# A change to a kernel

A Trainium2 kernel in raw Bass. Each change is traced through the code before it is run; then its result is given, and at the end why.

## The inputs

From the reference program:

~~~python
D_MODEL = 1024
BATCH = 1
SEQ = 256
DEPTH = 2
EXPAND = 2
D_INNER = EXPAND * D_MODEL
N_MEM = 256
EPS = 1e-6
NEG = -1e30
BIG = 1e30
POOL_WINDOWS = (2, 4, 8, 16)
POOL_WIDTH = 3 * D_INNER // 8
POOL_GROUP = POOL_WIDTH // len(POOL_WINDOWS)
RET_HEADS = 4
RET_DK = 128
RET_DV = 192
RET_CHUNK = 128
ROPE_BASE = 10000.0
MEM_HEADS = 4
MEM_DH = 128
MEM_WIDTH = MEM_HEADS * MEM_DH
NSA_HEADS = 12
NSA_KV = 2
NSA_HPG = NSA_HEADS // NSA_KV
NSA_DH = 128
CMP_BLOCK = 32
CMP_STRIDE = 16
CMP_HIDDEN = 256
SLC_BLOCK = 64
SLC_TOPK = 8
WINDOW = 512
NSA_QBLOCK = 32
REL_BUCKETS = 32
REL_MAX_DIST = 128
EVEN_SPLITS = (POOL_WIDTH, RET_HEADS * RET_DK, RET_HEADS * RET_DK, RET_HEADS * RET_DV, MEM_WIDTH, D_INNER)
ODD_SPLITS = (NSA_HEADS * NSA_DH,) + (NSA_KV * NSA_DH,) * 6 + (3 * NSA_HEADS, MEM_WIDTH, D_INNER)
EVEN_COLS = sum(EVEN_SPLITS)
ODD_COLS = sum(ODD_SPLITS)
GRID_W = 64
NA_HEADS = 8
NA_HEAD_DIM = 64
NA_WIN_ROWS = 8
NA_WIN_COLS = 16
MLA_HEADS = 8
MLA_Q_RANK = 384
def setup_inputs(seed=0):
    out = dict(first_inputs(seed))
    for name, value in second_inputs(seed + 1).items():
        if name != "x":
            out[name + "_2"] = value
    return out
def setup_inputs(seed=0):
    import zlib
    import numpy as np
    out = dict(_drawn_inputs(seed))
    spreads = {}
    factors = {'mem_norm_g': 8.0,
     'od_cmp_pe': 3.039,
     'od_cmp_b1': 8.0,
     'norm_mix_2': 7.392,
     'na_rpb_2': 6.171,
     'mla_q_norm_2': 8.0,
     'mla_kv_norm_2': 8.0,
     'norm_moe_2': 3.784,
     'norm_ple_2': 178.154,
     'norm_final_2': 181.211}
    for name, (base, spread) in spreads.items():
        noise = np.random.default_rng([zlib.crc32(name.encode()), seed]).standard_normal(out[name].shape)
        drawn = base * np.exp(spread * noise) if base else spread * noise
        out[name] = __import__('jax').numpy.asarray(drawn.astype(out[name].dtype))
    for name, factor in factors.items():
        out[name] = (out[name] * factor).astype(out[name].dtype)
    return out
~~~

## The kernel

This version passes the check below. Parts that the changes do not touch are left out, as marked.

~~~python
from contextlib import ExitStack
import itertools
import numpy as np
import concourse.bass as bass
from concourse import mybir
ALU = mybir.AluOpType
ACT = mybir.ActivationFunctionType
F32 = mybir.dt.float32
AX = mybir.AxisListType.X
P = 128
T = 256
TT = T // P
D = 1024
KC = D // P
EPS = 1e-6
NEG = -1e30
RING = 12
SLOT = 2048
RH, RDK, RDV = 4, 128, 192
# ... lines 20 to 29 left out
NAH, NAD = 8, 64
NADR, NADC = 15, 31
GRIDW = 64
MLH, MLN, MLR, MLV = 8, 64, 32, 64
QR, KVR = 384, 256
LATC = (QR + KVR + MLR) // 3
NE, CAP = 16, 32
BATCH = 4
NBIAS = 5 * NADC + GRIDW
# ... lines 39 to 41 left out
def const_arrays():
    i = np.arange(P)
    cols = [np.eye(P, dtype=np.float32)]
    at = {"ident": (0, P)}
    def put(name, a):
        a = np.asarray(a, np.float32).reshape(P, -1)
        at[name] = (sum(c.shape[1] for c in cols), a.shape[1])
# ... lines 49 to 69 left out
    put("quad", np.tile(np.eye(32), (4, 1)))
# ... lines 71 to 77 left out
    big = 16 + (np.log(np.maximum(n, 1).astype(np.float32) / 16) / np.log(128 / 16) * 16).astype(np.int32)
# ... lines 79 to 86 left out
        self.eng, self.sem, self.base, self.n, self.saved = eng, sem, 0, 0, []
# ... lines 88 to 98 left out
class Ring:
    def __init__(self):
        self.n, self.extra, self.saved = 0, 0, []
    def next(self):
        n = self.n
        self.n += 1
        return n % RING, n // RING + 1 + self.extra, n
# ... lines 106 to 113 left out
def attention(heads, fill, s="S", t="T", v="V"):
    fill = list(fill)
    take = lambda: [fill.pop(0)] if fill else []
# ... lines 117 to 124 left out
    take = lambda: [fill.pop(0)] if fill else []
# ... lines 126 to 161 left out
PLE_G = proj("pg", 0, 1, 2, 3)
# ... lines 163 to 165 left out
def task_at(l, name, i):
# ... lines 167 to 172 left out
    for m in range(l + 1):
        used += sum((n + m) % PBANKS == b for n in range(len(LAYER_TASKS) if m < l else k))
# ... lines 175 to 178 left out
OUT_BANK = {0: 4, 1: 0, 2: 4}
OUT_CHUNKS = {0: [12, 14, 6, 8, 10, 0, 2, 4], 1: [12, 14, 0, 2, 4, 6, 8, 10], 2: [0, 2, 4, 6]}
POOL_ORDER = (2, 1, 0)
# ... lines 182 to 188 stand in the diff
        n = SHARE.get(name, 1)
        return [(name, i // n)] if i % n == 0 else []
    if entry[0] == "out":
        return [("out", entry[1], i) for i in range(len(OUT_ROWS[entry[1]]))]
    if entry[0] == "cmp":
        return [("cmp1", i) for i in range(8)]
    if entry[0] == "cmpO":
# ... lines 196 to 199 left out
MOE_UNITS = 12
PLE_UNITS = [u for e in PLE_G for u in units_of(e)]
def slots_of(units, start=0):
    at = {}
    for u in units:
        at[u] = start
        start += 1 + (u[0] in SPLIT)
    return at, start
# ... lines 208 to 214 stand in the diff
EARLY = [("nav", 0), ("nav", 1)]
SPLIT_LAYER = [u for u in LAYER_UNITS + PLE_UNITS if u[0] in SPLIT and u not in HEADS]
AHEAD = 3
def with_outs(plan):
    out = []
    for e in plan:
# ... lines 221 to 238 left out
def with_splits(plan, at):
    plan = with_outs(plan)
    def unit_of(e):
        if e[0] == "proj":
            return e[1], e[2] // SHARE.get(e[1], 1)
        return ("out", *e[1:]) if e[0] == "outu" else ("cmp1", 7)
    tasks = [k for k, e in enumerate(plan) if e[0] in ("proj", "cmp", "outu")]
# ... lines 246 to 252 stand in the diff
                if high - at[unit_of(plan[tasks[m]])] > RING - 1:
                    break
                where = tasks[m] + 1 if m == n - 1 else tasks[m + 1]
            put.setdefault(where, []).append(("split", *unit))
    out = []
    for k, e in enumerate(plan):
        out += put.get(k, []) + [e]
# ... lines 260 to 280 left out
for _h in range(NH - 1):
    ODD_PLAN_V.insert(ODD_PLAN_V.index(("NS", _h)) + 1, ("NF", _h))
_k = ODD_PLAN_V.index(("NS", NH - 1))
ODD_PLAN_V[_k - 1:_k + 1] = [("NS", NH - 1), _w[2], ("NF", NH - 1)]
ODD_PE = list(ODD)
for _h in range(NH - 1):
    _k = ODD_PE.index(("NT", _h))
    assert ODD_PE[_k + 1] == ("NS", _h + 1)
    ODD_PE[_k:_k + 2] = [("NS", _h + 1), ("NT", _h)]
# ... lines 290 to 295 stand in the diff
LAYER_PLAN[_k:_k] = _late
LAST = (4, 4, 2)
def build(nc, a, out, at):
    ctx = ExitStack()
    with ctx:
        def sem(name):
            return ctx.enter_context(nc.semaphore(name))
        start = (nc.sbuf_base + 31) // 32 * 32
        ring = ctx.enter_context(nc.sbuf_tensor("ring", [P, RING * SLOT], F32))
        WORDS = 28500
        big = ctx.enter_context(nc.sbuf_tensor("big", [P, WORDS], F32))
        R32 = mybir.dt.float32r
        ring_r = nc.alloc_sbuf_tensor_at("ring_r", [P, RING * SLOT], R32, offset=start)
        big_r = nc.alloc_sbuf_tensor_at("big_r", [P, WORDS], R32, offset=start + 4 * RING * SLOT)
# ... lines 310 to 314 left out
        def take(words):
            top[0] += words
            assert top[0] <= WORDS, top[0]
            return top[0] - words
        def view(off, rows, *dims, start=0):
            n = int(np.prod(dims))
            v = big[start:start + rows, off:off + n]
            if len(dims) == 1:
                return v
            names = "abcd"[:len(dims)]
            return v.rearrange(f"p ({' '.join(names)}) -> p {' '.join(names)}",
                               **{c: d for c, d in zip(names, dims)})
# ... lines 327 to 372 left out
        on = view(u_at, P, TT, RH * RDV)
# ... lines 374 to 392 left out
        S_W = 528
# ... lines 394 to 408 left out
        yb = view(sx_at, P, TT, D)
        top[0] = memT_at
        na_at = take(3072)
        naq, nak, nav = (view(na_at + 1024 * i, P, *d) for i, d in enumerate([(4, T), (4, T), (TT, 512)]))
        mlT = view(na_at, P, 4, T)
        B_at = take(4096)
        B = view(B_at, P, NAH, TT, T)
        KT, QT = view(B_at, MLN + MLR, MLH, T), view(B_at + 2048, MLN + MLR, MLH, T)
        F_at = take(NAH * NBIAS)
        Fb = view(F_at, P, NAH, NBIAS)
        Q = view(F_at, P, TT, MLH, MLN + MLR)
# ... lines 420 to 426 stand in the diff
        rw = view(rw_at, P, KC, NE)
        gm = view(take(KC), P, KC)
        ptile = view(G_at + 16 * T, P, TT, T)
        b_S, b_pT = view(u_at, P, 2, TT, T), view(u_at + 1024, P, 2, TT, T)
        xg = view(th_at, P, KC, BATCH, CAP)
# ... lines 432 to 460 left out
        spare_in = [sem(f"spare_in{i}") for i in range(SPARES)]
        units_in = [sem(f"unit_in{s}") for s in range(RING)]
        begun = sem("weights_begun")
# ... lines 464 to 471 left out
        probs_ready, pT_psum, pT_ready, pv_done, pv_read = (
            sem(n) for n in ("probs_ready", "pT_psum", "pT_ready", "pv_done", "pv_read"))
# ... lines 474 to 493 left out
                "slots", "gathered", "xg", "combine_psum", "combine", "up", "tanh", "act", "hT_psum", "hT", "down",
                "out", "scattered", "x"))
        ple_pT, ple_pTs = sem("ple_pT_psum"), sem("ple_pT")
# ... lines 497 to 502 stand in the diff
        def done(eng, ins, s, n):
            ins.then_inc(s, 1)
            eng.wait_ge(s, n)
        waited = sem("waited")
        def stand(eng):
            eng.sem_inc(waited, 1)
# ... lines 509 to 513 left out
        def wait_evicted(eng, l, name, i):
            _, b, n = task_at(l, name, i)
# ... lines 516 to 520 left out
        def slot_at(l, unit, second=False):
# ... lines 522 to 546 left out
        def slot_words(s, n, words=ring):
            return words[:, s * SLOT:s * SLOT + n]
        def split_norm(l, j):
            return j - 1 if l is None else 2 + j // 2 + 2 * l
        def att_at(l, h):
            return h if l is None else 2 * MH + h + l * (NAH + MLH)
        def norm_at(l, j):
            return j if l is None else 4 + j + 3 * l
        def normT_at(l, j):
            return j if l is None else 3 + j + 3 * l
        def rows_at(l, j):
# ... lines 558 to 563 stand in the diff
                "o_gate": lambda i: (P, 2 * i)}
        GATES = [t for t in FIRST_TASKS if t[0] in G_OF]
        block = ctx.enter_context(nc.Block())
        @block.sync
        def _(sp):
# ... lines 569 to 587 left out
            def load(src, rows, *dims, split=False):
# ... lines 589 to 591 left out
                sp.dma_start(slot_view(s, rows, *dims), src).then_inc(units_in[s], 16)
# ... lines 593 to 635 left out
            def tall_l(m, l, n, c0, cols, r0=0, rows=None, split=False):
                rows = rows or n
                load(rows_of(m, l, n, r0, rows, c0, cols).rearrange("(k p) c -> p k c", p=P), P, rows // P, cols,
                     split=split)
            def deep(m, row, per):
# ... lines 641 to 647 left out
                sp.dma_start(ring[:, s * SLOT:s * SLOT + per * D], src).then_inc(units_in[s], 16)
            def half_rows(m, row, h):
# ... lines 650 to 653 left out
                sp.dma_start(ring[:, s * SLOT:s * SLOT + 4 * D], src).then_inc(units_in[s], 16)
            def deep_half(m, row, h):
# ... lines 656 to 658 left out
                sp.dma_start(ring[:, s * SLOT:s * SLOT + 2 * D], src[:, 2 * D * h:2 * D * (h + 1)]).then_inc(units_in[s], 16)
            for l in range(LAYERS):
                for unit in LAYER_UNITS:
                    name, i = unit[0], unit[1]
                    if name == "lat":
                        tall_l(a["w_in_2"], l, D, l_off[name] + LATC * i, LATC, split=True)
                    elif name in l_off:
                        tall_l(a["w_in_2"], l, D, l_off[name] + 256 * i, 256, split=True)
                    elif name == "wq":
                        tall_l(a["mla_wq_up_2"], l, QR, 384 * i, 384)
                    elif name == "wkv":
                        tall_l(a["mla_wkv_up_2"], l, KVR, 512 * i, 512)
# ... lines 671 to 677 stand in the diff
                ups = [a["moe_w1_2"], a["moe_w3_2"]]
                def spare(i):
                    row = first + (i // 2) * D
# ... lines 681 to 697 left out
                sp.wait_ge(pv_read, att_at(l, NAH + MLH))
# ... lines 699 to 705 left out
                half_rows(ups[0], first + D, 0)
                sp.wait_ge(rt_psum, TT * (l + 1))
                spare(3)
                half_rows(ups[1], first + D, 0)
# ... lines 710 to 715 stand in the diff
                        expert((l * NE + BATCH + q) * D + b * (BATCH * D), q == BATCH - 1)
                    w.leave(NE // BATCH - 1)
                for name, i in PLE_UNITS:
                    tall_l(a["ple_gate_w_2"], l, D, 256 * i, 256, split=True)
# ... lines 720 to 727 left out
        def _(pe):
            mm = nc.tensor.matmul
            w = Ring()
            class Unit:
                before = 1
                def __init__(s, l=None, split=None, slots=1, late=False):
                    s.slot, rnd, _ = w.next()
                    s.low = None
                    if slots > 1:
                        pe.wait_ge(units_in[s.slot], 16 * rnd)
                        for _ in range(slots - 1):
                            pe.sem_inc(units_in[w.next()[0]], 16)
                    elif split:
                        if split in HEADS:
                            s.low = (heads_low, HEADS.index(split) + 1 + l * len(HEADS))
                        else:
                            s.low = (lo_ready, split_at(l, split) + 1)
                        s.high, rnd, _ = w.next()
                        if late:
                            pe.wait_ge(units_in[s.high], 16 * rnd)
                        else:
                            pe.wait_ge(*s.low)
                    else:
                        pe.wait_ge(units_in[s.slot], 16 * rnd)
                    s.first, s.step = True, Unit.before
                    Unit.before = 2 if split else slots
                def at(s, rows, *dims):
                    v = ring[0:rows, s.slot * SLOT:s.slot * SLOT + int(np.prod(dims))]
                    return v.rearrange("p (a b) -> p a b", a=dims[0])
                def parts(s, n):
                    return [slot_words(x_, KC * n, ring_r).rearrange("p (a b) -> p a b", a=KC) for x_ in (s.slot, s.high)]
                def hold(s):
                    s.first = False
                    return s
                def release(s):
                    s.first, s.step = True, 2
                    return s
                def mark(s, ins):
                    if s.first:
                        if s.step:
                            ins.then_inc(begun, s.step)
                        s.first = False
                    return ins
            class Spare(Unit):
# ... lines 772 to 775 left out
                def at(s, rows, *dims):
                    return s.words
            unit = [None]
# ... lines 779 to 818 left out
            def feat(bank, n, src, k_n, chunks=2, wv=None):
                width = n // chunks
                for c in range(chunks):
                    cols = slice(c * width, (c + 1) * width)
                    for k in range(k_n):
                        if src is uT or isinstance(src, list):
                            lo, hi = unit[0].parts(n)
                            rh, rl = (uTh_r, uT_r) if src is uT else src
                            wh, wl, xh, xl = hi[:, k, cols], lo[:, k, cols], rh[:, k, :], rl[:, k, :]
# ... lines 828 to 834 left out
            def tok(bank, n, src, k_n, wv=None):
                for t in range(TT):
                    toks = slice(t * P, (t + 1) * P)
                    for k in range(k_n):
                        if src is uT or isinstance(src, list):
                            lo, hi = unit[0].parts(n)
                            rh, rl = (uTh_r, uT_r) if src is uT else src
                            wh, wl, xh, xl = hi[:, k, :], lo[:, k, :], rh[:, k, toks], rl[:, k, toks]
# ... lines 843 to 849 left out
            def pool_chunk(dst, c, wv):
                b, q = c - c % 3, 4 * (c // 3)
                even, odd = [(b, q), (b + 1, q + 1)], [(b + 1, q + 2), (b + 2, q + 3)]
                for r0, r1, pairs, c0 in {0: [(0, P, even, 0)], 1: [(0, 64, even, P), (64, P, odd, 0)],
                                          2: [(0, P, odd, 64)]}[c % 3]:
                    ins = product(dst[r0:r1], [(wv[:, k, c0:c0 + r1 - r0], pooled[:, n, :]) for k, n in pairs], True, True)
                return ins
# ... lines 857 to 863 stand in the diff
                if name == "e_mk":
                    ins = feat(bank, 256, memT, KC)
                elif name == "e_mv":
                    ins = tok(bank, 256, memT, KC)
# ... lines 868 to 879 left out
                elif name == "pool":
                    pe.wait_ge(pooled_ready, 3)
                    wv = U.at(P, 6, RDV)
                    for c in range(2):
                        ins = pool_chunk(bank[:, c * T:(c + 1) * T], 2 * i + c, wv)
                elif name == "wq":
                    if i == 0:
                        pe.wait_ge(ln_ready, 4 * l + 3)
                    wv = U.at(P, 3, 384)
# ... lines 889 to 891 left out
                elif name == "wkv":
                    wv = U.at(P, 2, 512)
                    if i % 3 < 2:
                        for kk in range(2):
                            for hh in range(2):
                                c0 = (2 * (i % 3) + hh) * P
                                ins = U.mark(mm(bank[hh * MLN:(hh + 1) * MLN, 0:T], wv[:, kk, c0:c0 + MLN],
                                                lnkv[:, kk, :], start=kk == 0, stop=kk == 1))
                    else:
                        for t in range(TT):
                            for kk in range(2):
# ... lines 903 to 916 stand in the diff
                elif name == "pg":
                    ins = tok(bank, 256, uT, KC)
                else:
# ... lines 920 to 942 left out
            def pair_scores(l, h, i):
                if h == 0:
                    pe.wait_ge(exp_done, 2 * i)
                    wait_evicted(pe, l, "naq", 0), wait_evicted(pe, l, "nak", 0)
                else:
                    pe.wait_ge(negmax, i)
                if h == NAH // 2:
                    wait_evicted(pe, l, "naq", 1), wait_evicted(pe, l, "nak", 1)
# ... lines 951 to 966 left out
            def values(h, i, kind):
                pe.wait_ge(pT_ready, i + 1)
                if i >= 1:
                    pe.wait_ge(pv_read, i)
                if h % 2 == 0:
                    wait_evicted(pe, None, kind + "_mv", h // 2)
                for kt in range(TT):
                    v = (e_mv if kind == "e" else o_mv)[:, kt, h * P:(h + 1) * P]
                    pt = (e_pT if kind == "e" else o_pT)[:, h % 2, kt, :]
                    ins = mm(banks[7][:, (h % 2) * T:(h % 2 + 1) * T], v, pt, start=kt == 0, stop=kt == TT - 1)
                ins.then_inc(pv_done, 1)
            def pair_values(h, i, kind):
                pe.wait_ge(pT_ready, i + 2)
                pe.wait_ge(pv_read, i)
                if kind == "na" and h == 0:
                    wait_evicted(pe, l, "nav", 0), wait_evicted(pe, l, "nav", 1)
# ... lines 983 to 1022 left out
            def out_proj(l, j):
# ... lines 1024 to 1027 left out
                if j == 1:
# ... lines 1029 to 1032 left out
                    pe.wait_ge(pv_read, 2 * MH)
                    pe.wait_ge(n_read, NH)
                if j == 2:
                    pe.wait_ge(exp_done, 2 * att_at(l, NAH + MLH))
                    pe.wait_ge(pv_read, att_at(l, NAH + MLH))
                n, late = len(OUT_ROWS[j]), LAST[j]
                def tile(U, i, t):
# ... lines 1040 to 1046 left out
                    for kk, term, half in order:
                        gh, gl_ = g_high(j, c)[0:rows, kk, toks], G_r[0:rows, c + kk, toks]
                        g, wv = ((gh, wh), (gh, wl), (gl_, wh))[term]
# ... lines 1050 to 1056 left out
                for i in range(n):
# ... lines 1058 to 1061 left out
                    U = Unit(l, ("out", j, i))
# ... lines 1063 to 1097 left out
            def tile_product(bank, c0, U, l, j, t, fresh, chunk_waits):
                lo, hi = U.parts(256)
# ... lines 1100 to 1108 left out
            def tile_rest(bank, c0, U, t):
                lo, hi = U.parts(256)
                pe.wait_ge(*U.low)
# ... lines 1112 to 1115 left out
            def wait_bank(l, name, i):
                _, b, n = task_at(l, name, i)
                pe.wait_ge(evict[b], n - 1)
                return banks[b]
            def values_start(l):
                held = []
                for t in range(TT):
                    if t:
                        rows_T(l, 0, 1)
                    for i in range(2):
                        if t == 0:
                            held.append(Unit(l, ("nav", i), late=True))
                            bank = wait_bank(l, "nav", i)
# ... lines 1129 to 1140 left out
            def embed_gates(l):
                held = []
                def part(t, n):
                    bank = wait_bank(l, "pg", 2 * t + n // 2) if n % 2 == 0 else bank_of(l, "pg", 2 * t + n // 2)
# ... lines 1145 to 1152 left out
                    ins = tile_rest(bank_of(l, "pg", 2 * t + n // 2), (n % 2) * T, held[n], t)
# ... lines 1154 to 1172 left out
            for j, plan in enumerate((EVEN, ODD_PE)):
                kind = "eo"[j]
                P_, _ = (e_P, e_pT) if j == 0 else (o_P, o_pT)
                for entry in plan:
# ... lines 1177 to 1190 left out
                    elif what == "bias":
                        pe.wait_ge(table_in, 32)
                        pe.wait_ge(setup_sb, 2)
                        mm(banks[3][0:NH, :], table, hot, start=True, stop=True).then_inc(setup_psum, 1)
# ... lines 1195 to 1223 left out
                    elif what == "RO":
                        pe.wait_ge(r_att, h + 1)
                        if h == 0:
                            pe.wait_ge(pv_read, MH)
# ... lines 1228 to 1247 left out
                    elif what == "cmp":
                        pe.wait_ge(exp_done, 4 * MH)
                        pe.wait_ge(pT_ready, 2 * MH)
                        pe.wait_ge(pv_read, 2 * MH)
                        for kv in range(2):
                            pe.wait_ge(c_x, kv + 1)
                            for part in range(4):
                                U = Unit()
                                wv = U.at(P, KC, 256)
# ... lines 1257 to 1269 left out
                    elif what == "cmpO":
                        wait_evicted(pe, None, "o_gl", 0)
# ... lines 1272 to 1274 left out
                        U = Unit()
                        wv = U.at(P, 4, P)
# ... lines 1277 to 1309 left out
            for l in range(LAYERS):
                values_start(l)
                for entry in LAYER[2:]:
# ... lines 1313 to 1325 left out
                    elif what == "LN":
                        pe.wait_ge(lat_ready, 4 * (l + 1))
                        pe.wait_ge(krr_ready, l + 1)
                        pe.wait_ge(exp_done, 2 * att_at(l, NAH))
                        pe.wait_ge(pT_ready, att_at(l, NAH))
# ... lines 1331 to 1392 left out
                keep_after(1).then_inc(begun, Unit.before)
# ... lines 1394 to 1407 left out
                def batch(b):
# ... lines 1409 to 1412 left out
                    for k in range(KC):
                        for t in range(TT):
                            ins = mm(banks[4 + 2 * (k // 4)][:, (k % 4) * P:(k % 4 + 1) * P], u[:, t, k * P:(k + 1) * P],
                                     onehot[:, t].rearrange("p q s -> p (q s)"), start=t == 0, stop=t == TT - 1)
                        if k % 4 == 3:
                            ins.then_inc(gathered, 1)
                    for q in range(BATCH):
                        m = l * NE + b * BATCH + q
                        for up in range(2):
                            for part in range(2):
                                if q == 0 and up == 0:
                                    pe.wait_ge(xg_ready, 2 * g4 + part + 1)
                                if isinstance(b, int):
                                    U = Spare(l, 2 * q + up) if part and q < 2 else Unit(slots=2)
                                    wv = U.at(P, 4, D)
                                elif part == 0:
                                    U = Unit(slots=4)
                                    wv = U.at(P, 8, D)
                                else:
                                    wv = wv[:, 4:8, :]
# ... lines 1433 to 1455 left out
                        for part in range(2):
                            halves = q == BATCH - 1 and part == 1
                            for n in range(2):
                                if halves or n == 0:
                                    U = Unit(slots=1 if halves else 2)
                                    wv = U.at(P, 2 if halves else 4, D)
                                for half in range(2):
                                    for r in range(2):
                                        c, f = 32 * (2 * half + r), P * part + 32 * (2 * n + r)
                                        ins = U.mark(mm(banks[4][c:c + 32, :], hT[:, f:f + 32],
                                                        wv[:, r if halves else 2 * n + r, half * 512:(half + 1) * 512],
# ... lines 1467 to 1469 left out
                        for t in range(TT):
                            for half in range(2):
                                mm(banks[2 * t + half][:, :], comb[64 * half:64 * half + 64, t * P:(t + 1) * P],
# ... lines 1473 to 1478 stand in the diff
                    w.leave(NE // BATCH - 1)
                embed_gates(l)
        @block.scalar
        def _(act):
            A = nc.scalar.activation
            act.dma_start(big[:, con_at:con_at + ncon], a["consts"]).then_inc(consts_in, 16)
# ... lines 1485 to 1493 left out
            def tile_ss(t, src, sums=ss):
                A(u[:, t, :], src, ACT.Square, accum_out=sums[:, t:t + 1]).then_inc(norm_ss[t], 1)
            def tile_scale(l, j, t, src):
                act.wait_ge(norm_rstd[t], norm_at(l, j) + 1)
                A(u[:, t, :], src, ACT.Copy, scale=rstd[:, t:t + 1]).then_inc(u_ready[t], 1)
            def split(l, *unit):
                s0, rnd, _ = slot_at(l, unit)
                s1, _, free = slot_at(l, unit, True)
                act.wait_ge(units_in[s0], 16 * rnd)
# ... lines 1503 to 1505 left out
                A(slot_words(s1, n, ring_r)[0:r], slot_words(s0, n)[0:r], ACT.Copy).then_inc(units_in[s1], 16)
            def split_gated(l, j, i):
                c, r = OUT_CHUNKS[j][i], OUT_ROWS[j][i][1]
                if j == 0:
                    if i < 2:
                        act.wait_ge(qkT_psum, 4)
                        act.wait_ge(pv_read, 2 * i + 2)
# ... lines 1513 to 1518 left out
                elif j == 1:
                    if i < 2:
                        wait_done(act, None, "o_gate", 5)
                        act.wait_ge(pv_read, MH + 2 * i + 2)
# ... lines 1523 to 1526 left out
                A(g_high(j, c)[0:r], G[0:r, c:c + 2, :], ACT.Copy).then_inc(g_hi, 1)
# ... lines 1528 to 1544 left out
            def copy(dst, src, s):
                return A(dst, src, ACT.Copy).then_inc(s, 1)
# ... lines 1547 to 1564 left out
            def evacuate(l, name, i):
                bank = bank_of(l, name, i)
                b = bank[:, :].rearrange("p (t c) -> p t c", t=2)
                if name in G_OF:
# ... lines 1569 to 1573 left out
                    A(th[0:r, gi % 2], b[0:r], ACT.Tanh, scale=0.5).then_inc(tanh_ready, 1)
                elif name in COPY:
                    wait_done(act, l, name, i)
                    if name == "e_za":
                        act.wait_ge(rows_clear, 3)
                        if POOL_ORDER.index(i):
                            act.wait_ge(pooled_ready, POOL_ORDER.index(i))
# ... lines 1581 to 1597 left out
                elif name == "wkv":
                    wait_done(act, l, name, i)
                    if i % 3 < 2:
                        h0 = 4 * (i // 3) + 2 * (i % 3)
# ... lines 1602 to 1627 left out
            for j, plan in enumerate((EVEN_PLAN, ODD_PLAN)):
                P_, pT_ = (e_P, e_pT) if j == 0 else (o_P, o_pT)
                for entry in plan:
# ... lines 1631 to 1676 left out
                    elif what == "memory":
                        act.wait_ge(r_o, RH)
                        act.wait_ge(pooled_ready, 3)
                        A(memory_o[0], memT, ACT.Copy).then_inc(mem_high, 1)
# ... lines 1681 to 1700 left out
                    elif what == "cmpT":
                        act.wait_ge(c_hT, 1)
                        for n in range(4):
# ... lines 1704 to 1706 left out
                            A(ct[:, n, 0:30], cz[:, n, 0:30], ACT.Tanh, scale=0.5).then_inc(c_z, 1)
                    elif what == "cmpO":
                        act.wait_ge(c_out, 1)
                        A(kcmp[:, 0:30], banks[7][:, 0:30], ACT.Copy, scale=0.5).then_inc(c_ready, 1)
                        A(vcmp, banks[7][0:NCMP, P:3 * P].rearrange("p (g c) -> p g c", g=2), ACT.Copy,
                          scale=0.5).then_inc(c_ready, 1)
                    elif what == "NS":
                        act.wait_ge(n_max, h + 1)
                        for t in range(TT):
                            base = sx_at + (h % 2) * 2 * S_W + t * S_W
                            for br, (off, n) in enumerate(((2 * T, NCMP), (0, P * (t + 1)), (T, P * (t + 1)))):
                                s_ = view(base + off, P, n)
# ... lines 1719 to 1730 left out
            for l in range(LAYERS):
# ... lines 1732 to 1743 left out
                for entry in LAYER_PLAN[1:]:
                    what, h = entry[0], entry[1]
                    if what == "proj":
                        evacuate(l, *entry[1:])
                    elif what == "split":
                        split(l, *entry[1:])
                    elif what == "outu":
                        split_gated(l, *entry[1:])
                    elif what == "S":
                        na = h < NAH
# ... lines 1754 to 1759 stand in the diff
                             banks[5 + h % 2][0:MLN + MLR, :].rearrange("p (h c) -> p h c", h=2), QT_ready)
                def rows_u(t):
                    act.wait_ge(norm_rstd[t], norm_at(l, 1) + 1)
                    A(u[:, t, :].rearrange("p (r q) -> p q r", r=8),
                      x[:, t, :].rearrange("p (q r) -> p q r", r=8), ACT.Copy,
# ... lines 1765 to 1780 left out
                with act.Fori(0, NE // BATCH) as b:
                    for q in range(BATCH):
                        m = l * NE + b * BATCH + q
                        act.wait_ge(up_done, 2 * m + 1)
                        A(mth, banks[5][:, 0:256], ACT.Tanh, scale=0.5).then_inc(th_ready, 1)
# ... lines 1786 to 1813 left out
        def _(dve):
# ... lines 1815 to 1829 left out
            def tile_parts(l, j, t, gains):
                s_, toks = split_norm(l, j), slice(t * P, (t + 1) * P)
# ... lines 1832 to 1834 left out
                for k in range(KC):
                    if k == 4:
                        dve.wait_ge(uTh_ready, 8 * s_ + 4 * t + 4)
                    V.scalar_tensor_tensor(
                        out=uT_r[:, k, toks], in0=banks[4 + 2 * t + k // 4][:, (k % 4) * P:(k % 4 + 1) * P],
                        scalar=gains[:, k:k + 1], in1=uTh_r[:, k, toks].bitcast(F32), op0=ALU.mult,
                        op1=ALU.subtract).then_inc(uTl_ready, 1)
                dve.wait_ge(uTl_ready, 2 * KC * s_ + KC * (t + 1))
# ... lines 1843 to 1848 left out
            def gained(t):
                V.tensor_tensor(yb[:, t, :], x[:, t, :], finalg, ALU.mult).then_inc(y_ready, 1)
# ... lines 1851 to 1858 left out
            def split(l, *unit):
                s0, _, _ = slot_at(l, unit)
                s1, rnd, _ = slot_at(l, unit, True)
                dve.wait_ge(units_in[s1], 16 * rnd)
                n, r = words_of(*unit), rows_of_unit(unit)
                V.tensor_tensor(slot_words(s0, n, ring_r)[0:r], slot_words(s0, n)[0:r],
                                slot_words(s1, n, ring_r).bitcast(F32)[0:r], ALU.subtract).then_inc(lo_ready, 1)
            def split_gated(l, j, i):
                c, r = OUT_CHUNKS[j][i], OUT_ROWS[j][i][1]
                dve.wait_ge(g_hi, g_at(l, j, i) + 1)
                V.tensor_tensor(G_r[0:r, c:c + 2, :], G[0:r, c:c + 2, :], g_high(j, c).bitcast(F32)[0:r],
                                ALU.subtract).then_inc(g_split, 1)
# ... lines 1871 to 1882 left out
            def evacuate_task(l, name, i):
# ... lines 1884 to 1918 left out
                elif name in ("ya", "yb"):
# ... lines 1920 to 1925 left out
                    if name == "yb":
                        wait_evicted(dve, l, "yb", i)
# ... lines 1928 to 1939 left out
                elif name == "pg":
                    wait_evicted(dve, l, "pg", i)
                    for c in range(4):
                        wait_evicted(dve, l, "pw", c)
                    t, cols, th_ = i // 2, slice(512 * (i % 2), 512 * (i % 2 + 1)), view(th_at + 512 * (i % 2), P, 512)
# ... lines 1945 to 1964 left out
            for j, plan in enumerate((EVEN_PLAN, ODD_PLAN_V)):
                for entry in plan:
# ... lines 1967 to 1991 left out
                    elif what == "memory":
                        dve.wait_ge(mem_high, 1)
                        V.tensor_tensor(memory_o[1], memT, memory_o[0].bitcast(F32), ALU.subtract).then_inc(mem_low, 1)
# ... lines 1995 to 2119 left out
            for l in range(LAYERS):
                gl = layer_gains(l)
                tile_parts(l, 0, 1, gl)
                for entry in LAYER_PLAN:
# ... lines 2124 to 2131 left out
                    elif what == "S" and h < NAH:
                        dve.wait_ge(nabias, NAH * l + h + 1)
                        dve.wait_ge(sc_done, i + 1)
                        dve.wait_ge(pT_psum, i - 1)
                        s_ = b_S[:, h % 2]
# ... lines 2137 to 2139 left out
                        done(dve, V.tensor_reduce(nbias[:, h % 2, :], s_, AX, ALU.max, negate=True), negmax, i + 1)
                        recip(h, i)
                    elif what == "S":
                        smax(h, i, (MLN + MLR) ** -0.5)
                        recip(h, i)
                    elif what == "V":
                        dve.wait_ge(pv_done, i + 1)
# ... lines 2147 to 2152 stand in the diff
                        for n, (src, wd) in enumerate(((ql, QR), (kvl, KVR))):
                            for t in range(TT):
                                last = V.tensor_tensor_reduce(
                                    out=view(th_at, P, 512)[:, 0:wd], in0=src[:, t, :], in1=src[:, t, :], scale=1.0,
# ... lines 2157 to 2221 left out
                with dve.Fori(0, NE // BATCH) as b:
                    g4 = l * (NE // BATCH) + b
                    steps.enter(b, BATCH)
                    V.tensor_tensor(onehot, con("iota").unsqueeze(1).unsqueeze(1).broadcast_to([P, TT, BATCH, CAP]),
                                    idxT[:, :, bass.ds(b * BATCH, BATCH)].unsqueeze(3)
                                    .broadcast_to([P, TT, BATCH, CAP]), ALU.is_equal).then_inc(onehot_ready, 1)
# ... lines 2228 to 2246 left out
                for t in range(TT):
                    for half in range(2):
                        dve.wait_ge(scattered, 4 * NE * (l + 1) - 3 + 2 * t + half)
# ... lines 2250 to 2276 left out
        def _(pool):
# ... lines 2278 to 2308 left out
            def split(l, name, i):
                s0, _, _ = slot_at(l, (name, i))
                s1, rnd, _ = slot_at(l, (name, i), True)
                pool.wait_ge(units_in[s1], 16 * rnd)
                n = words_of(name, i)
                g.tensor_tensor(slot_words(s0, n, ring_r), slot_words(s0, n), slot_words(s1, n, ring_r).bitcast(F32),
                                ALU.subtract).then_inc(heads_low, 1)
# ... lines 2316 to 2319 left out
            for j, plan in enumerate((EVEN, ODD)):
                for entry in plan:
# ... lines 2322 to 2335 left out
                    elif entry[1:2] == ("e_za",):
# ... lines 2337 to 2366 left out
                        pool.wait_ge(pooled_ready, POOL_ORDER.index(i) + 1)
                    elif what == "NT":
# ... lines 2369 to 2371 left out
                        s_ = strided(base + S_W, P, (T, 2), (1, T))
                        g.tensor_tensor(s_, s_, fac[:, 1, 1:3].unsqueeze(2).broadcast_to([P, 2, T]),
                                        ALU.mult).then_inc(n_probs, 1)
            for l in range(LAYERS):
# ... lines 2376 to 2398 left out
                with pool.Fori(0, NE // BATCH) as b:
                    for q in range(BATCH):
                        m = l * NE + b * BATCH + q
                        if q == 0:
                            pool.wait_ge(onehot_ready, l * (NE // BATCH) + b + 1)
# ... lines 2404 to 2418 left out
def kernel(**inputs):
# ... lines 2420 to 2422 left out
    consts, at, decay, hot = const_arrays()
# ... lines 2424 to 2431 left out
~~~

## The check

Each version is built for the chip and then run in the instruction-level simulator with its race detector on. The run must end, and the outputs must be finite and agree with the reference within bounds. A version can fail by a data race, a semaphore race, a deadlock, NaN or inf, wrong values, a read of memory that it has not written, or a refusal by the build. The simulator fills memory that was never written with NaN and refuses most reads of bytes that still belong to an earlier tile. The race detector takes semaphore waits and drains, with what follows from them, as order. Queue order serves between TensorE's matmuls and transposes, except in the row-tile case below; on another engine it does not order a compute instruction's write after an earlier compute instruction's read, whatever the distance. It also counts as data races, when nothing orders them, two engines on one PSUM bank and 32-partition quadrant, reads included; two matmuls from different row tiles of one tiling mode into one bank and quadrant; and two Pool instructions in which different Q7 cores both read or both write the same 16 partitions, the cores being counted from each operand's start partition. A wait on an engine's compute instruction covers its earlier compute instructions. Most reads of SBUF or PSUM bytes last written under another tensor's name are refused, padding included.

## Change 1, to the kernel above

~~~diff
--- before.py
+++ after.py
@@ -182,7 +182,7 @@
 RET_CHUNKS = [(0,), (1, 2), (3,), (4, 5)]
 SHARE = {"pool": 3, "wq": 2, "wkv": 3, "ya": 2, "yb": 2, "pw": 2}
 SPLIT = {"o_mk", "o_mv", "e_xq", "e_gate", "e_rq", "e_rk", "e_rv", "e_za", "o_xq", "o_gate", "o_q", "o_kc", "o_vc", "o_ks", "o_vs",
-         "o_kw", "o_vw", "o_gl", "naq", "nak", "nav", "lat", "ga", "gb", "pg", "out"}
+         "o_kw", "o_vw", "o_gl", "naq", "nak", "nav", "lat", "ga", "gb", "ya", "pg", "out"}
 def units_of(entry):
     if entry[0] == "proj":
         name, i = entry[1:]
@@ -208,7 +208,8 @@
 FIRST_AT, FIRST_SLOTS = slots_of(FIRST_UNITS)
 LAYER_AT, _n = slots_of(LAYER_UNITS)
 SPARES = 4
-PLE_AT, PER_LAYER = slots_of(PLE_UNITS, _n + NE * MOE_UNITS - 2 * SPARES)
+PASSED = 2
+PLE_AT, PER_LAYER = slots_of(PLE_UNITS, _n + NE * MOE_UNITS - 2 * SPARES + PASSED)
 LAYER_AT.update(PLE_AT)
 SPLIT_FIRST = [u for u in FIRST_UNITS if u[0] in SPLIT]
 HEADS = [("pg", 0), ("pg", 3)]
@@ -246,7 +247,7 @@
     put = {}
     for n, k in enumerate(tasks):
         unit = unit_of(plan[k])
-        if unit[0] in SPLIT and unit not in HEADS + EARLY:
+        if unit[0] in SPLIT and unit not in HEADS + EARLY and ("split", *unit) not in sum(put.values(), []):
             high = at[unit] + 1
             where = k
             for m in range(n - 1, max(n - 1 - AHEAD, -1), -1):
@@ -290,6 +291,9 @@
 LAYER_PLAN = with_splits(LAYER, LAYER_AT)
 _first = [e for e in LAYER_PLAN if e[0] == "split"][:2]
 LAYER_PLAN = _first + [e for e in LAYER_PLAN if e not in _first]
+def put_behind(plan, mark, entry):
+    plan.insert(plan.index(mark) + 1, entry)
+put_behind(LAYER_PLAN, ("QT", 3), ("heads", "ya", 0, 4))
 _late = [("split", "gb", 1), ("split", "gb", 2)]
 LAYER_PLAN = [e for e in LAYER_PLAN if e not in _late]
 _k = LAYER_PLAN.index(("LN", 0)) + 1
@@ -420,7 +424,11 @@
         ql, kvl = view(take(TT * QR), P, TT, QR), view(take(TT * KVR), P, TT, KVR)
         lnq, lnkv = view(take(3 * T), P, 3, T), view(G_at + 18 * T, P, 2, T)
         mlv = view(na_at + 1024, P, TT, 512)
-        naT = view(take(1024), P, 4, T)
+        heads_hi = {"ya": big_r[:, F_at:F_at + 4 * T]}
+        naT_at = take(1024)
+        naT = view(naT_at, P, 4, T)
+        heads_all = {"ya": big[:, naT_at:naT_at + 4 * T]}
+        heads_lo = {"ya": big_r[:, naT_at:naT_at + 4 * T]}
         krr, krb = view(take(64), P, TT, MLR), view(take(64), P, TT, MLR)
         rp_at = take(4 * 128)
         rw_at = take(128)
@@ -497,6 +505,7 @@
         v_step, s_step, g_step = sem("vector_step"), sem("scalar_step"), sem("pool_step")
         onehot_ready = sem("moe_onehot")
         x_ple = sem("x_embedded")
+        heads_high, heads_parts = sem("heads_high"), sem("heads_parts")
         y_out, stored = sem("y_out"), sem("stored")
         mem_high, mem_low = sem("memory_high"), sem("memory_low")
         warm_clear = sem("warm_clear")
@@ -558,6 +567,8 @@
             return j if l is None else 3 + j + 2 * l
         def out_at(l, j):
             return j if l is None else 2 + l
+        def heads_at(l, name, c):
+            return 4 * l + c
         def layer_gains(l):
             return gT[:, GC_L + l * GL:GC_L + (l + 1) * GL]
         G_OF = {"e_gate": lambda i: (P, 2 * i),
@@ -671,7 +682,7 @@
                     elif name == "pw":
                         tall_l(a["ple_w_2"], l, 256, 512 * i, 512)
                     elif name in ("ya", "yb"):
-                        tall_l(a["w_na_o_2"] if name == "ya" else a["w_mla_o_2"], l, 512, 512 * i, 512)
+                        tall_l(a["w_na_o_2"] if name == "ya" else a["w_mla_o_2"], l, 512, 512 * i, 512, split=name in SPLIT)
                     else:
                         tall_l(a["w_out_2"], l, D, 0, D, OUT_ROWS[2][unit[2]][0], 256, split=True)
                 first = l * NE * D
@@ -710,6 +721,8 @@
                 down(first + D)
                 for q in range(2, BATCH):
                     expert(first + q * D, q == BATCH - 1, whole=False)
+                for _ in range(PASSED):
+                    w.next()
                 with sp.Fori(0, NE // BATCH - 1) as b:
                     w.enter(b, BATCH * MOE_UNITS)
                     for q in range(BATCH):
@@ -857,7 +870,7 @@
             def project(l, name, i):
                 k, b, n = task_at(l, name, i)
                 if i % SHARE.get(name, 1) == 0:
-                    unit[0] = Unit(l, (name, i) if name in SPLIT else None)
+                    unit[0] = Unit(l, (name, i // SHARE.get(name, 1)) if name in SPLIT else None)
                 if not isinstance(n, int) or n > 1:
                     pe.wait_ge(evict[b], n - 1)
                 bank, U = banks[b], unit[0]
@@ -903,14 +916,26 @@
                                 vals = wv[:, kk, :].rearrange("p (h s) -> p h s", h=4)[:, :, MLN:MLN + MLV]
                                 ins = mm(bank[:, t * T:(t + 1) * T].rearrange("p (h s) -> p h s", h=4),
                                          lnkv[:, kk, t * P:(t + 1) * P], vals, start=kk == 0, stop=kk == 1)
-                elif name in ("ya", "yb"):
-                    src, h0 = (naT, 0) if name == "ya" else (mlT, NAH)
-                    wv = U.at(P, 4, 512)[:, :, (i % 2) * 256:(i % 2 + 1) * 256]
+                elif name == "ya":
+                    cols = slice((i % 2) * 256, (i % 2 + 1) * 256)
+                    lo, hi = (slot_words(s_, 4 * 512, ring_r).rearrange("p (a b) -> p a b", a=4)[:, :, cols]
+                              for s_ in (U.slot, U.high))
+                    xh, xl = (h_[name].rearrange("p (k t) -> p k t", k=4) for h_ in (heads_hi, heads_lo))
+                    if i == 0:
+                        pe.wait_ge(heads_parts, heads_at(l, name, 3) + 1)
+                    for c in range(2):
+                        for k in range(4):
+                            w_ = slice(c * P, (c + 1) * P)
+                            for term, (wv, xv) in enumerate(((hi, xh), (hi, xl), (lo, xh))):
+                                ins = U.mark(mm(bank[:, c * T:(c + 1) * T], wv[:, k, w_], xv[:, k, :],
+                                                start=k == term == 0, stop=k == 3 and term == 2))
+                elif name == "yb":
                     for k in range(4):
                         if i == 0:
-                            pe.wait_ge(pv_read, att_at(l, h0 + 2 * k + 1) + 1)
+                            pe.wait_ge(pv_read, att_at(l, NAH + 2 * k + 1) + 1)
+                        wv = U.at(P, 4, 512)[:, :, (i % 2) * 256:(i % 2 + 1) * 256]
                         for c in range(2):
-                            ins = U.mark(mm(bank[:, c * T:(c + 1) * T], wv[:, k, c * P:(c + 1) * P], src[:, k, :],
+                            ins = U.mark(mm(bank[:, c * T:(c + 1) * T], wv[:, k, c * P:(c + 1) * P], mlT[:, k, :],
                                             start=k == c == 0, stop=k == 3, skip_group_check=True))
                 elif name == "pw":
                     ins = tok(bank, 256, pT, 2, wv=U.at(P, 2, 512)[:, :, (i % 2) * 256:(i % 2 + 1) * 256])
@@ -1473,6 +1498,9 @@
                                    ob[64 * half:64 * half + 64, :], start=False, stop=True,
                                    skip_group_check=True).then_inc(scattered, 1)
                 batch(0)
+                for _ in range(PASSED):
+                    pe.sem_inc(units_in[w.next()[0]], 16)
+                Unit.before += PASSED
                 with pe.Fori(0, NE // BATCH - 1) as b:
                     w.enter(b, BATCH * MOE_UNITS)
                     batch(b + 1)
@@ -1754,6 +1782,11 @@
                         exps(h, att_at(l, h), b_S, 1.0 if na else (MLN + MLR) ** -0.5, not na)
                     elif what == "T":
                         copy_pT(h, att_at(l, h), b_pT)
+                    elif what == "heads":
+                        for c in range(*entry[2:]):
+                            act.wait_ge(pv_read, att_at(l, 2 * c + 1 + NAH * (h == "yb")) + 1)
+                        ins = A(heads_hi[h][:, T * entry[2]:T * entry[3]], heads_all[h][:, T * entry[2]:T * entry[3]], ACT.Copy)
+                        ins.then_inc(heads_high, entry[3] - entry[2])
                     elif what == "QT":
                         act.wait_ge(QT_psum, 4 * l + h + 1)
                         copy(QT[:, 2 * h:2 * h + 2, :],
@@ -2147,6 +2180,11 @@
                         r = slice(NAD * (h % 2), NAD * (h % 2) + NAD)
                         dst = (naT if h < NAH else mlT)[r, (h % NAH) // 2, :]
                         done(dve, V.tensor_copy(dst, banks[7][r, (h % 2) * T:(h % 2 + 1) * T]), pv_read, i + 1)
+                    elif what == "heads":
+                        w_ = slice(T * entry[2], T * entry[3])
+                        dve.wait_ge(heads_high, heads_at(l, h, entry[3] - 1) + 1)
+                        V.tensor_tensor(heads_lo[h][:, w_], heads_all[h][:, w_], heads_hi[h][:, w_].bitcast(F32),
+                                        ALU.subtract).then_inc(heads_parts, entry[3] - entry[2])
                     elif what == "latent":
                         for c in range(3):
                             wait_evicted(dve, l, "lat", c)
~~~

### Trace

1. Hunks in order.
 - `SPLIT` gains "ya".
 - `PASSED = 2` is added to the start of the PLE slots.
 - `with_splits` drops a second split of the same unit.
 - `LAYER_PLAN` gets `("heads","ya",0,4)` behind `("QT",3)`.
 - `heads_hi` is placed at `F_at` (big_r), `heads_all` at naT (big) and `heads_lo` at naT (big_r).
 - Semaphores `heads_high` and `heads_parts` and the function `heads_at` are added.
 - sync: ya loads take `split=name in SPLIT`, and two ring slots are skipped before the expert loop.
 - PE: the unit index is divided by SHARE, ya becomes a three-term product, yb keeps the old code, and after `batch(0)` there are two `sem_inc`s and `Unit.before += PASSED`.
 - ACT and DVE: a "heads" branch each.

2. Size of the ya unit. 512 rows by 512 columns give 4 blocks of 512, so 4*512 = 2048 words = SLOT. The PE view is `slot_words(s_, 4 * 512, ring_r)`, the full slot. `words_of` is left out; 8*256 is also 2048. The matmul operands `hi`, `lo`, `xh`, `xl` are all float32r views, which agrees with the other split products.

3. Does heads_hi overwrite live Q or Fb? It covers words F_at to F_at+1023, while Q needs 2*8*96 = 1536 and Fb 8*219 = 1752. The ACT entry stands behind `("QT",3)`, where `act.wait_ge(QT_psum, 4 * l + h + 1)` asks for 4l+4, so the transposes of Q are complete by then. Fb belongs to the neighbourhood attention; the ACT entry also waits pv_read up to `att_at(l, 7) + 1`, and the last of those values follows the scores that used the bias. This closes within the layer. How a later layer refills F_at is in left-out lines.

4. The in-place low part. ACT reads naT through `heads_all` (big, last written by DVE's `tensor_copy` under big) and writes heads_hi under big_r. The increment `heads_high` is 4, and DVE waits `heads_at(l,"ya",3) + 1` = 4l+4. DVE then reads naT under big and heads_hi under big_r, and writes naT under big_r. PE waits `heads_parts` 4l+4 at i = 0, and later tasks sit behind it on the same queue. Names and order close on those waits. DVE's own read of naT follows its `pv_read` increments through ACT's wait and `heads_high`.

5. Accumulation of ya. For c = 0, start is set only at k = term = 0, and it clears the bank's bits; c = 1 starts again at k = 0 after c = 0 has finished all 12 products. The later clear removes bits, not data, so the finished half stays. This closes, as the Trainium skill's PSUM page describes the bits.

6. Alignment of the ring. Two ya units each gain a low-part slot, so `_n` rises by 2. A four-slot unit at slot 10 would run past slot 11. The 40 slots of `batch(0)` come in pairs at most, and parity is kept; then 2 passed slots make the shift 4, so the loop's four-slot units keep their alignment modulo 4. sync calls `w.next()` twice and PE calls it twice with `sem_inc` 16, so the two sides index the same slots and the rounds of `units_in` agree.

7. Now `begun`. A unit's constructor does `s.first, s.step = True, Unit.before`, and its first matmul does `ins.then_inc(begun, s.step)`: it reports the slots of the previous unit. The last unit of `batch(0)` has `halves` true (q = 3, part = 1, n = 1), so slots = 1 and `Unit.before = 1`. Then `Unit.before += PASSED` makes 3. The first Unit of `batch(b + 1)` (q = 0, up = 0, part = 0, slots = 4) takes step 3. For the first trip this is right: 1 slot plus 2 passed.

8. Is this right for the second trip? `pe.Fori(0, NE // BATCH - 1)` is a run-time loop: `isinstance(b, int)` separates the direct call from the loop body, so the body is traced once and the step 3 sits in the instruction for all three trips. Before the second trip, the previous unit is the body's own last halves unit with 1 slot, and no slot was passed. The correct increment is 1. In the earlier code both entries had `before` = 1, so one constant served. `w.enter` belongs to Ring, a module-level class, and cannot reach `Unit.before`, a class variable local to the PE function.

9. The counts per trip. Four experts of 12 slots make 48. Increments in trip 1 total 3 + 47, which restores the true count, 2 passed slots included. Trip 2 adds 3 + 47 = 50 for 48 slots, so `begun` is 2 ahead from its first matmul; trip 3 makes it 4 ahead.

10. Does being 2 ahead release a slot too soon? An expert's units are 4, 4, 2, 2 (the last expert ends in 1, 1). True release counts within an expert are 0, 4, 8, 10, 12. The next expert's units at 12, 16, 20 reuse slots 0, 4, 8 and need 4, 8 and 10 released. Being 2 ahead, the load into slots 8 and 9 is permitted at true count 8, which is the first matmul of the down unit that occupies slots 8 and 9. The exact wait in `load`/`deep` is left out, but it must ask for at least the ring distance: the earlier code's increments were exact, so slack of two slots there is not shown. The remaining down matmuls still read `wv` in slots 8 and 9 while the DMA writes them.

11. Could another wait order that DMA? The printed sync body is `w.enter`, `expert(...)`, `w.leave`, with no printed wait on `down` or `scattered` in the loop. DMA issue waits only on the sequencer, and the Trainium skill's DMA page says the SDMA engines themselves do not wait on semaphores. `units_in` orders a load before its consumer, not the old reader before the load. In trip 3, 4 ahead, the exposure is wider: it permits a four-slot up load before its old unit has been read. Excess in `begun` cannot make a `>=` wait hang.

12. Forecast. The heads buffers close on `heads_high`, `heads_parts`, `QT_psum` and `pv_read`, and the slot indices agree. The fixed step of 3 inside the PE loop over-counts `begun` on every trip after the first, so weight DMAs lose their order against the matmuls still reading those ring slots. The detector should report a data race in the expert loop; wrong values would be only a later result of the same fault.

Verdict before the run: it fails with a data race (chance of passing: 8 in 100).

### Result

The version failed with a data race.

~~~text
RaceCondition: Single-core race (core 0)
WRITE(ring) without proper synchronization with prior op READ(ring) which is PE instruction #5368, but this WRITE is only synchronized with PE instructions through #5366. The current op is SDMA packets on HWDGE queue of SP (qSPDynamicHW) engines 0,1,2,3,4,5,6,7,8,9,10,11,12,13,14,15 (#175 on engine 0).
Prior Instruction I-6386 :  PE Matmult out=[dt.float32@bank4_set+32768:[[512, 32], [1, 512]]] in=[dt.float32@ring_set+8704:[[24576, 128], [1, 512]], dt.float32@big_set+11908:[[28500, 128], [1, 32]]] start_tensor_calc=True stop_tensor_calc=False tile_size=(128, 32) tile_position=(0, 64) 
Current Instruction I-388 :  SP DMACopy wait:S[weights_begun]>=R[SP_tmp_385] out=[dt.float32@ring_set+8192:[[24576, 128], [1, 4096]], R64[SP_bcreg0_lo:SP_bcreg0_hi]] in=[dt.float32@in_moe_w2_2_set:R[SP_tmp_378][[4096, 128], [1, 4096]], R64[SP_bcreg0_lo:SP_bcreg0_hi]] queue=qSPDynamicHW mode=Copy oob_is_err=True cce_op=AluOpType.bypass single_packet=False ant_dge_precooked=True  update:S[unit_in4]+=16
~~~

## Trying a fix

Steps 8 to 10 found this. The `moe_w2` DMA refills slots 4 and 5 from word 8192. Matmul #5368 reads word 8704 there, the third product of the old down unit; `weights_begun`, two ahead, covers only its first, #5366. `Unit.before += PASSED` must be paid once, outside the loop.

~~~diff
--- before.py
+++ after.py
@@ -1501,5 +1501,6 @@
                 for _ in range(PASSED):
                     pe.sem_inc(units_in[w.next()[0]], 16)
-                Unit.before += PASSED
+                pe.wait_ge(scattered, 4 * (l * NE + BATCH))
+                pe.sem_inc(begun, PASSED)
                 with pe.Fori(0, NE // BATCH - 1) as b:
                     w.enter(b, BATCH * MOE_UNITS)
~~~

`scattered` rises by four per expert, so the new wait covers every matmul of `batch(0)`. The `sem_inc` then pays the two passed slots once, and the loop's first step is 1 on every trip. The wait is on increments already queued on PE, so it cannot hang. What remains is a fault that the race hid, most likely in how the next layer refills the words at `F_at` that `heads_hi` now shares; those lines are left out. Chance of passing: 77 in 100.

The patched version passed the check.

The run confirms the count: with 3 no longer in the loop body and the two passed slots paid once, no race is left; the patched version was not run on a chip. The patch cures the fault and keeps the whole change. It gives up PE running on past `batch(0)` before its last `scattered` increment. "Two ahead" fits the second trip, but at four ahead the same matmul releases the load. The fault feared at `F_at`, a guess at left-out lines, did not appear.

## Why change 1 failed

`mark` reports the previous unit's slots, and `pe.Fori` traces its body once, so the step given to the body's first unit has to suit both the entry and each return from the body's own end. The earlier kernel passed no slots: both ways in came from a one-slot unit, and 1 served every trip. A chip would be exposed too: per the Trainium skill's DMA page the engines do not wait on semaphores, so the early issue can overwrite unread weights.

The trace in hindsight. The forecast was right, and by the real cause. Steps 7 and 8 decided it, and step 9's 50 increments for 48 slots recounts correctly. Step 10 has the release arithmetic right, but "occupies slots 8 and 9" is false as ring slots: those are offsets within an expert. The message gives slots 4 and 5, so the loop's experts start at slot 8. Step 10 also rested on the left-out wait of the loads; the message settles that the load waits on `weights_begun`. Step 3's later refill of `F_at` stays on left-out lines; the patched version leaves that code unchanged and passes.

To carry over. When a build-time counter is adjusted just before a run-time loop whose body is traced once, check that the increment baked into the first instruction of the body is also right when the body follows itself.
